# A change to a kernel

A Trainium2 kernel in Tile. Each change is traced through the code before it is run; then its result is given, and at the end why.

## The inputs

From the reference program:

~~~python
D_MODEL = 1024
BATCH = 1
SEQ = 1024
DEPTH = 1
DEC_BATCH = 8
DEC_SEQ = 1
PAST_LEN = 1024
PAGE_SIZE = 128
D_MIX = D_MODEL
ATTN_WIDTH = D_MIX // 2
POOL_WIDTH = D_MIX - ATTN_WIDTH
HEAD_DIM = 64
N_HEADS = ATTN_WIDTH // HEAD_DIM
KV_HEADS = 2
IDX_HEADS = 8
IDX_DIM = 64
TOPK_MAX = 256
Q_BLOCK = 128
POOL_WINDOWS = (2, 4, 8, 16)
POOL_GROUPS = len(POOL_WINDOWS)
POOL_GC = POOL_WIDTH // POOL_GROUPS
POOL_HIST = max(POOL_WINDOWS) - 1
EPS = 1e-6
N_PAGES = PAST_LEN // PAGE_SIZE
N_PHYS_PAGES = (DEC_BATCH * N_PAGES * 5) // 4
COLS = (ATTN_WIDTH, KV_HEADS * HEAD_DIM, KV_HEADS * HEAD_DIM, IDX_HEADS * IDX_DIM, IDX_DIM, IDX_HEADS,
        ATTN_WIDTH, POOL_WIDTH, POOL_WIDTH)
N_IN = sum(COLS)
SPLITS = tuple(int(s) for s in np.cumsum(COLS)[:-1])
kernel_name = 'hymba_dsa_pool_adaln_step'
_drawn_inputs = setup_inputs
def setup_inputs(seed: int = 0) -> dict:
    key = jax.random.key(seed)
    ks = jax.random.split(key, 20)
    f32 = jnp.float32
    nrm = lambda k, s, sc: jax.random.normal(k, s, f32) * sc
    perm = jax.random.permutation(ks[0], N_PHYS_PAGES)
    page_table = perm[:DEC_BATCH * N_PAGES].reshape(DEC_BATCH, N_PAGES).astype(jnp.int32)
    return {
        'x_prompt': nrm(ks[1], (BATCH, SEQ, D_MODEL), 1.0),
        'x_sample': nrm(ks[2], (DEC_BATCH, DEC_SEQ, D_MODEL), 1.0),
        'cache_k': nrm(ks[3], (DEPTH, N_PHYS_PAGES, PAGE_SIZE, KV_HEADS, HEAD_DIM), 1.0),
        'cache_v': nrm(ks[4], (DEPTH, N_PHYS_PAGES, PAGE_SIZE, KV_HEADS, HEAD_DIM), 1.0),
        'cache_kidx': nrm(ks[5], (DEPTH, N_PHYS_PAGES, PAGE_SIZE, IDX_DIM), 1.0),
        'state_pool': nrm(ks[6], (DEPTH, DEC_BATCH, POOL_HIST, POOL_WIDTH), 1.0),
        'page_table': page_table,
        'c_prompt': nrm(ks[7], (BATCH, D_MODEL), 1.0),
        'c_sample': nrm(ks[8], (DEC_BATCH, D_MODEL), 1.0),
        'norm_w': 1.0 + nrm(ks[9], (DEPTH, D_MODEL), 0.1),
        'w_ada': nrm(ks[10], (DEPTH, D_MODEL, 3 * D_MODEL), D_MODEL ** -0.5 * 0.5),
        'b_ada': nrm(ks[11], (DEPTH, 3 * D_MODEL), 0.02),
        'w_in': nrm(ks[12], (DEPTH, D_MODEL, N_IN), D_MODEL ** -0.5),
        'q_norm_w': 1.0 + nrm(ks[13], (DEPTH, HEAD_DIM), 0.1),
        'k_norm_w': 1.0 + nrm(ks[14], (DEPTH, HEAD_DIM), 0.1),
        'w_pool': nrm(ks[15], (DEPTH, POOL_GROUPS, POOL_GC, POOL_GC), POOL_GC ** -0.5),
        'pool_scale': 1.0 + nrm(ks[16], (DEPTH, POOL_WIDTH), 0.1),
        'w_out': nrm(ks[17], (DEPTH, D_MIX, D_MODEL), D_MIX ** -0.5),
    }
def setup_inputs(seed=0):
    import zlib
    import numpy as np
    out = dict(_drawn_inputs(seed))
    spreads = {}
    factors = {'cache_k': 4.874,
     'cache_v': 4.112,
     'cache_kidx': 4.588,
     'q_norm_w': 8.0,
     'pool_scale': 4.312}
    for name, (base, spread) in spreads.items():
        noise = np.random.default_rng([zlib.crc32(name.encode()), seed]).standard_normal(out[name].shape)
        drawn = base * np.exp(spread * noise) if base else spread * noise
        out[name] = __import__('jax').numpy.asarray(drawn.astype(out[name].dtype))
    for name, factor in factors.items():
        out[name] = (out[name] * factor).astype(out[name].dtype)
    return out
~~~

## The kernel

This version passes the check below. Parts that the changes do not touch are left out, as marked.

~~~python
from contextlib import ExitStack
import concourse.bass as bass
import concourse.tile as tile
from concourse import mybir
from concourse.masks import make_identity
from concourse._compat import with_exitstack
F32 = mybir.dt.float32
F32R = mybir.dt.float32r
BF16 = mybir.dt.bfloat16
F16 = mybir.dt.float16
I32 = mybir.dt.int32
I16 = mybir.dt.int16
U16 = mybir.dt.uint16
VLAG = 2
# ... lines 15 to 20 stand in the diff
LAG = 4
AF = mybir.ActivationFunctionType
ALU = mybir.AluOpType
AX = mybir.AxisListType
PSUM = bass.MemoryType.PSUM
P = 128
D = 1024
KT = D // P
S = 1024
NB = S // P
B = 8
N = S + B
# ... lines 33 to 36 left out
NPAGES = 8
CHUNKS = ((0, 344), (344, 344), (688, 344))
QCHUNKS = ((256, 388), (644, 388))
HEADS = 8
# ... lines 41 to 51 left out
):
# ... lines 53 to 73 left out
    const = ctx.enter_context(tc.tile_pool(name="const", bufs=1))
# ... lines 75 to 77 left out
    small = ctx.enter_context(tc.tile_pool(name="small", bufs=2))
    psb = ctx.enter_context(tc.tile_pool(name="psb", bufs=2, space=PSUM))
    pss = ctx.enter_context(tc.tile_pool(name="pss", bufs=2, space=PSUM))
    dram = ctx.enter_context(tc.tile_pool(name="dram", bufs=1, space=bass.MemoryType.DRAM))
    def row(name, dt=F32, n=N):
# ... lines 83 to 85 left out
    def s2k(name):
        return work.tile([P, 512], F32, tag="s2k", name=name, bufs=2)
# ... lines 88 to 91 left out
    def ps_small(name, shape=(P, 512), dt=F32):
        return pss.tile(list(shape), dt, tag="sm", name=name)
    side = [0]
    def ps_one(name, shape=(P, 512), dt=F32, tag="sb"):
        return pss.tile(list(shape), dt, tag=tag, name=name, bufs=1)
    def ps_side(name, shape=(P, 512), dt=F32):
        side[0] ^= 1
        return ps_one(name, shape, dt, ("sa", "sb")[side[0]])
    def ps_two(name, shape=(P, 512), dt=F32):
        return pss.tile(list(shape), dt, tag="sm", name=name)
# ... lines 102 to 104 left out
    def evac(out, in_):
        flip[0] ^= 1
        if flip[0]:
            nc.scalar.copy(out, in_)
        else:
            nc.vector.tensor_copy(out, in_)
    mm = nc.tensor.matmul
    queues = {}
    def beside(queue, gen, rate):
        queues.setdefault(queue, {"gens": [], "acc": 0.0})["gens"].append((gen, rate))
    def advance(q):
        gen, _ = q["gens"][0]
        for _ in gen:
            return
        q["gens"].pop(0)
    def late_load(dst, src):
        tc.keep_in_program_order(nc.sync.dma_start(dst, src))
    soon = []
    def tick():
        ready = soon[:]
        soon.clear()
        for f in ready:
            f()
        for q in queues.values():
            if q["gens"]:
                q["acc"] += q["gens"][0][1]
                while q["acc"] >= 1.0 and q["gens"]:
                    q["acc"] -= 1.0
                    advance(q)
    def lag(n):
        for _ in range(n):
            yield
    def pipeline(n, period, *stages):
        for t in range((n - 1) * period + max(o for o, _ in stages) + 1):
# ... lines 139 to 143 left out
    def drain(*names):
        for f in soon:
            f()
        soon.clear()
        for name in names:
            while queues.get(name, {"gens": []})["gens"]:
                advance(queues[name])
    ident = const.tile([P, P], F32, name="ident")
    make_identity(nc, ident)
# ... lines 153 to 166 left out
    nc.vector.memset(cmask[:, 0:P], 0.0)
    nc.gpsimd.affine_select(out=cmask[:, P:2 * P], in_=zero_b, pattern=[[-1, P]], compare_op=ALU.is_ge,
                            fill=MASKED, base=0, channel_multiplier=1)
    sel = const.tile([P, 9], F32, name="sel")
    nc.vector.tensor_tensor(sel, ident[:, 0:9], ident[:, 32:41], op=ALU.add)
    nc.vector.tensor_tensor(sel, sel, ident[:, 64:73], op=ALU.add)
    nc.vector.tensor_tensor(sel, sel, ident[:, 96:105], op=ALU.add)
    sel_p = const.tile([P, P], F32, name="sel_p")
    nc.vector.tensor_copy(sel_p, sel[:, 0:1].to_broadcast([P, P]))
    nhalf = const.tile([P, 24], F32, name="nhalf")
    nc.vector.memset(nhalf, -0.5)
    inv15 = const.tile([P, HIST], F32, name="inv15")
    nc.gpsimd.iota(inv15, pattern=[[1, HIST]], base=1, channel_multiplier=0,
                   allow_small_or_imprecise_dtypes=True)
    nc.vector.reciprocal(inv15, inv15)
    def rstd_of(out, ssq, n, d, parts=P):
        ms = small.tile([P, 16], F32, tag="ms", name="ms")[:parts, :n]
        y0 = small.tile([P, 16], F32, tag="y0", name="y0")[:parts, :n]
        t = small.tile([P, 16], F32, tag="yt", name="yt")[:parts, :n]
        nc.vector.tensor_scalar(ms, ssq, 1.0 / d, EPS, op0=ALU.mult, op1=ALU.add)
        nc.gpsimd.tensor_tensor(y0, ms, nhalf[:parts, :n], op=ALU.pow)
        def rest():
            nc.vector.tensor_tensor(t, y0, y0, op=ALU.mult)
            nc.vector.tensor_tensor(t, t, ms, op=ALU.mult)
            nc.vector.tensor_scalar(t, t, -0.5, 1.5, op0=ALU.mult, op1=ALU.add)
            nc.vector.tensor_tensor(out, y0, t, op=ALU.mult)
        return rest
    def rstd_steps(out, ssq, d):
# ... lines 195 to 199 left out
        yield from lag(6)
# ... lines 201 to 208 left out
    def load_ada(c0):
        t = wraw(f"ada{c0}")
        nc.sync.dma_start(t, w_ada_v[:, :, c0:c0 + P])
# ... lines 212 to 214 left out
    def load_w(name, pieces, split=True, queue=nc.sync):
        t = wraw(f"wr_{name}")
        o = 0
        for c0, n in pieces:
            tc.keep_in_program_order(queue.dma_start(t[:, :, o:o + n], w_in_v[:, :, c0:c0 + n]))
            o += n
        wraws[name] = t
        if split:
            split_w(name)
    def split_w(name, m=P, in_rows=False):
        t = wraws.pop(name)
        if in_rows:
            hi, lo = (row(f"w{x}_{name}", F32R, D).rearrange("p (k c) -> p k c", c=P) for x in "hl")
        else:
            hi = wst.tile([P, KT, P], F32R, tag="whi", name=f"wh_{name}")
            lo = wst.tile([P, KT, P], F32R, tag="wlo", name=f"wl_{name}")
        nc.scalar.copy(hi[:, :, :m], t[:, :, :m])
        nc.gpsimd.tensor_tensor(lo[:, :, :m], t[:, :, :m], hi[:, :, :m].bitcast(F32), op=ALU.subtract)
        wdone[name] = (hi, lo, m)
# ... lines 234 to 239 left out
    for i in range(NB):
        t = row(f"x{i}", n=D)
        nc.sync.dma_start(t, x_prompt[i * P:(i + 1) * P, :])
        xt.append(t)
# ... lines 244 to 251 left out
    def load_ada_rows(dt):
        ada_w[dt] = []
        for c0 in (dt * P, D + dt * P):
            t = row(f"ada{c0}", n=D).rearrange("p (k c) -> p k c", c=P)
# ... lines 256 to 265 left out
    ptab = const.tile([NPAGES, B], I32, name="ptab")
# ... lines 267 to 287 left out
        pt = ada_pt[dt]
# ... lines 289 to 310 left out
    def bank_set(name):
        pts = []
# ... lines 313 to 345 left out
    rest = rstds(0, 4)
# ... lines 347 to 353 left out
    rest = rstds(4, 5)
# ... lines 355 to 372 left out
    pxs = ps_small("pxs", (P, KT, B))
    for k in range(KT):
        nc.tensor.transpose(pxs[:, k, :], xs[:, k * P:(k + 1) * P], ident[0:B, 0:B])
    nc.vector.tensor_copy(xnTs, pxs)
    split_w("qi0")
    ada_ab(0)
    h_hi, h_lo, ht = [], [], {}
    def h_scaled(dt):
        ht[dt] = row(f"ht{dt}")
        nc.vector.scalar_tensor_tensor(ht[dt][:, 0:S], xT[dt], ada_A[:, dt, 0:1], scale_rows, op0=ALU.mult, op1=ALU.mult)
        nc.gpsimd.tensor_tensor(ht[dt][:, S:N], xnTs[:, dt, :], ada_A[:, dt, 1:9], op=ALU.mult)
        nc.gpsimd.tensor_tensor(ht[dt][:, S:N], ht[dt][:, S:N], ada_B[:, dt, 1:9], op=ALU.add)
    def h_upper(dt):
        h_hi.append(row(f"hh{dt}", F32R))
        nc.scalar.activation(h_hi[dt], ht[dt], AF.Identity, bias=ada_B[:, dt, 0:1])
    def h_lower(dt):
        h_lo.append(row(f"hl{dt}", F32R))
        nc.vector.scalar_tensor_tensor(h_lo[dt], ht.pop(dt), ada_B[:, dt, 0:1], h_hi[dt].bitcast(F32),
                                       op0=ALU.add, op1=ALU.subtract)
    def products(pt, w, k, c0, n):
        hi, lo, m = w
        for q, (wt, ht) in enumerate(((hi, h_hi), (hi, h_lo), (lo, h_hi))):
            mm(pt[:m, :n], wt[:, k, :m], ht[k][:, c0:c0 + n],
# ... lines 396 to 398 left out
    def project(name, chunks, consume, psums=None):
        w = wdone.pop(name)
        for ci, (c0, n) in enumerate(chunks):
            pt = (psums or ps_half)(f"pj_{name}{ci}")
            for k in range(KT):
                products(pt, w, k, c0, n)
                if k % 2:
                    tick()
            soon.append(lambda ci=ci, c0=c0, n=n, pt=pt: consume(ci, c0, n, pt[:w[2], :n]))
    QI, KI, Q, K, V, GA, U, GP = 768, 1280, 0, 512, 640, 1352, 1864, 2376
# ... lines 409 to 418 left out
    first = [("ki", pki[:, 0, :], CHUNKS[0]), ("ki", pki[:, 1, :], CHUNKS[1]), ("ki", ps_small("pj_ki2"), CHUNKS[2]),
             ("qi0", pqi[:, 0, :], QCHUNKS[0]), ("qi0", pqi[:, 1, :], QCHUNKS[1])]
    for dt in range(KT):
# ... lines 422 to 425 left out
        elif dt == 4:
            load_w("k", [(K, P)], split=False)
# ... lines 428 to 433 left out
        for i, (name, pt, (c0, n)) in enumerate(first):
            products(pt, wdone[name], dt, c0, n)
# ... lines 436 to 442 left out
    split_w("k")
    kiT = row("kiT")
    for (_, pt, (c0, n)), eng in zip(first[:3], (nc.scalar.copy, nc.vector.tensor_copy, nc.scalar.copy)):
        eng(kiT[0:72, c0:c0 + n], pt[0:72, :n])
    del wdone["ki"], wdone["qi0"]
    kih = row("kih", F32R, S)
    kil = row("kil", F32R, S)
    nc.scalar.copy(kih[0:64], kiT[0:64, 0:S])
    nc.scalar.copy(kih[64:128], kiT[0:64, 0:S])
    nc.vector.tensor_tensor(kil[0:64], kiT[0:64, 0:S], kih[0:64].bitcast(F32), op=ALU.subtract)
    nc.vector.tensor_tensor(kil[64:128], kiT[0:64, 0:S], kih[0:64].bitcast(F32), op=ALU.subtract)
    kidx_tok = row("kidx_tok", n=512).rearrange("p (b d) -> p b d", d=64)
    wtok = const.tile([P, NB, HEADS], F32, name="wtok")
    ki_s = const.tile([B, 64], F32, name="ki_s")
    wi_s = const.tile([B, HEADS], F32, name="wi_s")
# ... lines 458 to 479 stand in the diff
    def score_tile(b):
        if b == 2:
            sc = row("sc_24", n=S)
            score[2], score[4] = sc[:, 0:384], sc[:, 384:S]
        elif b != 4:
            score[b] = row(f"sc_{b}", n=S)[:, 0:(b + 1) * P]
        return score[b]
    def halves(L):
        return [(0, L)] if L <= 512 else [(0, L // 2), (L // 2, L // 2)]
    qis = {}
    def take_qi(i):
        stack = [rows.tile([P, 776], F32R, tag="row", name=f"qis{2 * i + s}") for s in range(2)]
        qis[i] = stack
        def take(ci, c0, n, pt):
            o = c0 - 256
            m = n if ci == 0 else n - B
            hi0, hi1 = stack[0][0:64, o:o + m], stack[1][64:128, o:o + m]
            nc.scalar.copy(hi0, pt[0:64, 0:m])
            nc.vector.tensor_tensor(stack[0][64:128, o:o + m], pt[0:64, 0:m], hi0.bitcast(F32), op=ALU.subtract)
            nc.scalar.copy(hi1, pt[64:128, 0:m])
            nc.vector.tensor_tensor(stack[1][0:64, o:o + m], pt[64:128, 0:m], hi1.bitcast(F32), op=ALU.subtract)
            if ci == 1:
                nc.vector.tensor_copy(qibd[0:64, :, 2 * i], pt[0:64, m:n])
# ... lines 503 to 510 stand in the diff
            n, nh = hv[0][1], len(hv)
            for s in range(2):
                h = 2 * i + s
                pt = ps_big(f"pi{b}_{h}")
                lhs = qis[i][s][:, (b - 2) * P:(b - 1) * P]
                for kk in (kih, kil):
                    for c, (l0, _) in enumerate(hv):
# ... lines 518 to 530 stand in the diff
        take0(ci, c0, n, pt[:, :n])
    amask = {0: cmask[:, P:2 * P], 1: cmask}
    for b in range(2, NB):
        amask[b] = const.tile([P, (b + 1) * P], BF16, name=f"amask{b}")
    def ordered_halves(hi, lo, src, sign):
        v = src.bitcast(I16).rearrange("p (n t) -> p n t", t=2)
        nc.vector.tensor_copy(hi, v[:, :, 1])
        nc.vector.tensor_copy(lo, v[:, :, 0].bitcast(U16))
# ... lines 539 to 544 left out
    def make_keys(b):
        L = (b + 1) * P
# ... lines 547 to 550 left out
        keys[b] = (k[:, o:o + L], k[:, o + L:o + 2 * L].bitcast(U16))
        yield from ordered_halves(*keys[b], score[b], junk_tile(f"sgn{b}", I16)[:, :L])
    masking = []
    def topk(blocks, act, start):
        nb = len(blocks)
        name = f"g{blocks[0]}"
        def st(n, dt=F32):
            return small.tile([P, 8], dt, tag=f"tk_{n}_{name}", name=f"{n}_{name}", bufs=1)[:, :nb]
        cnt, cand, prev, keep, least, H, low, ngt, need = (
            st(n) for n in ("cnt", "cand", "prev", "keep", "least", "H", "low", "ngt", "need"))
        def count(half, th, out, op=ALU.is_ge):
            for i, b in enumerate(blocks):
                L = (b + 1) * P
                if act:
                    junk = junk_tile(f"sg_{name}", tag="junka", bufs=1)
                    nc.scalar.activation(junk[:, :L], keys[b][half], AF.Sign, scale=-1.0, bias=th[:, i:i + 1],
                                         accum_out=out[:, i:i + 1])
                else:
                    junk = junk_tile(f"junk_{name}")
                    nc.vector.tensor_scalar(junk[:, :L], keys[b][half], th[:, i:i + 1], None,
# ... lines 571 to 582 left out
        yield from lag(start)
        for b in blocks:
            yield from make_keys(b)
            yield
        if act:
            for i, b in enumerate(blocks):
# ... lines 589 to 591 left out
        yield from search(0, H)
        if act:
# ... lines 594 to 597 left out
            for i, b in enumerate(blocks):
# ... lines 599 to 602 left out
        else:
            count(0, H, ngt, ALU.is_gt)
            yield
            nc.vector.tensor_tensor(least, least, ngt, op=ALU.subtract)
        for i, b in enumerate(blocks):
# ... lines 608 to 610 left out
        yield from search(1, low)
# ... lines 612 to 616 left out
        masking.append(name)
        for i, b in enumerate(blocks):
            L = (b + 1) * P
# ... lines 620 to 623 left out
            above = junk_tile(f"above{b}", F16)[:, :L]
            eq = junk_tile(f"eq{b}", F16)[:, :L]
            rank = junk_tile(f"rank{b}", F16)[:, :L]
# ... lines 627 to 643 left out
        masking.remove(name)
    rows_k = cache_k.rearrange("g (s t) d -> (g s) (t d)", t=8)
    rows_v = cache_v.rearrange("g (s t) d -> (g s) (t d)", t=8)
    rows_ki = cache_kidx.rearrange("g (s t) d -> (g s) (t d)", t=8)
# ... lines 648 to 654 stand in the diff
        nc.gpsimd.affine_select(out=expand, in_=expand, pattern=[[-1, P]], compare_op=ALU.is_ge,
                                fill=0.0, base=15, channel_multiplier=16)
# ... lines 657 to 664 stand in the diff
                                     in_offset=bass.IndirectOffsetOnAxis(ap=pidx[:, b:b + 1], axis=0))
    s_sc = const.tile([P, 9, B], F32, name="s_sc")
    s_m = const.tile([P, 9, B], F32, name="s_m")
    def s_bc(t):
        return t.unsqueeze(1).to_broadcast([P, 9, B])
    def sample_indexer():
        wis_bd = const.tile([B, B, HEADS], F32, name="wis_bd")
        nc.vector.tensor_tensor(wis_bd, ident[0:B, 0:B].unsqueeze(2).to_broadcast([B, B, HEADS]),
                                wi_s.unsqueeze(1).to_broadcast([B, B, HEADS]), op=ALU.mult)
        pw = ps_side("pwsb", (P, 64))
        mm(pw, ones_f[0:B, :], wis_bd.rearrange("p a b -> p (a b)"), start=True, stop=True)
# ... lines 676 to 680 left out
        p_ixn = ps_side("p_ixn", (B, B, HEADS))
        mm(p_ixn, ki_sT, qibd[0:64, :, 0:8], start=True, stop=True)
# ... lines 683 to 686 left out
        nc.vector.tensor_reduce(out=s_sc[0:B, 8, :], in_=rxn.rearrange("p (b h) -> p b h", h=HEADS), axis=AX.X,
# ... lines 688 to 697 left out
        def turn(b):
            pk[b] = ps_side(f"pkin{b}", (P, 4, P))
            for i in range(4):
                nc.tensor.transpose(pk[b][:, i, :], kin[b][:, i * P:(i + 1) * P], ident)
        def copy(b):
            kidT[b] = s2k(f"kidT{b}").rearrange("p (g d) -> p g d", d=P)
            nc.scalar.copy(kidT[b], pk[b])
        def dot(b):
            px[b] = ps_side(f"p_ix{b}", (P, NPAGES, HEADS))
            for i in range(4):
                mm(px[b][:, 2 * i:2 * i + 2, :], kidT[b][:, i, :],
                   qibd[:, b, :].rearrange("p (g h) -> p g h", g=2), start=True, stop=True)
        def weigh(b):
            rx[b] = small.tile([P, NPAGES, HEADS], F32, tag="s_rx", name=f"rx{b}")
            nc.vector.scalar_tensor_tensor(
                rx[b], px[b], 0.0, wsb[:, b * HEADS:(b + 1) * HEADS].unsqueeze(1).to_broadcast([P, NPAGES, HEADS]),
                op0=ALU.max, op1=ALU.mult)
            nc.vector.tensor_reduce(out=s_sc[:, 0:8, b], in_=rx[b], axis=AX.X, op=ALU.add)
        yield from pipeline(B, 2, (0, load), (5, turn), (6, copy), (8, dot), (9, weigh))
# ... lines 717 to 719 left out
    def sample_topk():
# ... lines 721 to 724 left out
        yield from ordered_halves(s_hi, s_lo, s_sc.rearrange("p g b -> p (g b)"), s_sg)
# ... lines 726 to 730 left out
        def total(flags, n):
            for _ in range(LAG):
                yield
            pt = ps_side("p_cnt", (P, n))
            for g in range(9):
                mm(pt, ones_b, flags[:, g], start=g == 0, stop=g == 8)
            yield
            return pt
        def search(src, t, base):
            nc.vector.memset(t, base)
            for shift in (13, 10, 7, 4, 1, 0):
# ... lines 742 to 749 left out
                pt = yield from total(fl.rearrange("p g j b -> p g (j b)"), n * B)
# ... lines 751 to 757 left out
        yield from search(s_hi, s_H, -32768.0)
        nc.vector.tensor_tensor(s_gt, s_hi, s_bc(s_H), op=ALU.is_gt)
        pt = yield from total(s_gt, B)
        nc.vector.tensor_copy(s_ngt, pt)
        nc.vector.tensor_tensor(s_least, s_least, s_ngt, op=ALU.subtract)
        nc.vector.tensor_tensor(s_eq, s_hi, s_bc(s_H), op=ALU.is_equal)
        nc.vector.tensor_tensor(s_lo, s_lo, s_eq, op=ALU.mult)
        yield from search(s_lo, s_low, 0.0)
        s_g2 = const.tile([P, 9, B], BF16, name="s_g2")
        nc.vector.tensor_tensor(s_g2, s_lo, s_bc(s_low), op=ALU.is_gt)
        pt = yield from total(s_g2, B)
        nc.vector.tensor_tensor(s_need, pt, s_ngt, op=ALU.add)
# ... lines 770 to 776 left out
        for _ in range(LAG):
            yield
        p_rk = ps_side("p_rk", (P, 2, B))
        mm(p_rk[:, 0, :], tri, s_row, start=True, stop=True)
        mm(p_rk[:, 1, :], ones_b, s_row, start=True, stop=True)
# ... lines 782 to 790 left out
    k_s = const.tile([B, P], F32, name="k_s")
    k_sT = const.tile([P, B], F32, name="k_sT")
    v_s = const.tile([B, P], F32, name="v_s")
    kv_dram = dram.tile([2, P, S], F32, name="kv_dram")
    def copy_out(dst):
        def take(ci, c0, n, pt):
            nc.scalar.copy(dst[:, c0:c0 + n], pt)
        return take
    def norm_k(pt, out, nblk, parts, name):
# ... lines 800 to 828 stand in the diff
            pb = ps_side(f"pkb{g}")
# ... lines 830 to 840 stand in the diff
        for g in range(2):
            pt = ps_two(f"pvt{g}", (P, 4, P))
            for i in range(4):
                b = 4 * g + i
                nc.tensor.transpose(pt[:, i, :], vTt[:, b * P:(b + 1) * P], ident)
            yield
            nc.scalar.copy(v_sb[:, 4 * g:4 * g + 4, :], pt)
        pt = ps_two("pvts", (B, P))
        nc.tensor.transpose(pt, vTt[:, S:N], ident)
        yield
        nc.scalar.copy(v_s, pt)
        yield from lag(2)
        nc.sync.dma_start(v_prompt.rearrange("(b p) d -> p b d", p=P), v_sb)
        nc.sync.dma_start(kv_dram[1], v_sb.rearrange("p b d -> p (b d)"))
# ... lines 855 to 883 stand in the diff
    late_load(hist, state_pool.rearrange("b t c -> (b t) c"))
    wp = const.tile([P, 4, P], F32, name="wp")
    late_load(wp, w_pool.rearrange("g c d -> c g d"))
    hsum = const.tile([P, 4, B], F32, name="hsum")
    up_out = row("up_out", n=512)[0:HIST + B]
    mix_dram = dram.tile([KT, P, N], F32, name="mix_dram")
    def history():
        late_load(pool_sample[:, 0:HIST - 1, :], state_pool[:, 1:HIST, :])
        p_hT = ps_two("p_hT", (P, 4, B * HIST))
        for g in range(4):
            nc.tensor.transpose(p_hT[:, g, :], hist[:, g * P:(g + 1) * P], ident[0:120, 0:120])
        yield
        for g, w in enumerate(POOL_WINDOWS):
# ... lines 897 to 901 left out
    def windows(g, u):
# ... lines 903 to 905 left out
        while d < w:
            nxt = row(f"ps{g}_{d}")
# ... lines 908 to 911 left out
            yield from lag(3)
        pooled[g] = cur
        nc.vector.tensor_tensor(cur[:, S:N], hsum[:, g, :], u[:, S:N], op=ALU.add)
        head = small.tile([P, HIST], F32, tag="phead", name=f"ph{g}")[:, 0:w - 1]
        nc.vector.tensor_tensor(head, cur[:, 0:w - 1], inv15[:, 0:w - 1], op=ALU.mult)
        nc.vector.scalar_tensor_tensor(cur[:, w - 1:N], cur[:, w - 1:N], 1.0 / w, u[:, w - 1:N],
                                       op0=ALU.mult, op1=ALU.subtract)
        nc.vector.tensor_tensor(cur[:, 0:w - 1], head, u[:, 0:w - 1], op=ALU.subtract)
        pt = ps_two(f"put{g}", (HIST + B, P))
        nc.tensor.transpose(pt, u[:, S - HIST:N], ident)
        yield
        nc.scalar.copy(up_out[:, g * P:(g + 1) * P], pt)
    def take_gp(g):
        def finish(ci, c0, n, sg):
            pq = ps_two(f"ppo{g}{ci}")
            mm(pq[:, :n], wp[:, g, :], pooled[g][:, c0:c0 + n], start=True, stop=True)
            yield
            t = t2k(f"pt{g}{ci}")
            nc.scalar.activation(t[:, :n], pq[:, :n], AF.Copy, scale=vT[:, 32 + g:33 + g])
            yield
            nc.gpsimd.tensor_tensor(sg[:, :n], sg[:, :n], t[:, :n], op=ALU.mult)
            yield from lag(2)
            nc.sync.dma_start(mix_dram[4 + g, :, c0:c0 + n], sg[:, :n])
        def take(ci, c0, n, pt):
            sg = t2k(f"sgp{g}{ci}")
            nc.scalar.activation(sg[:, :n], pt, AF.Silu)
            beside("pool", finish(ci, c0, n, sg), 1.0)
        return take
# ... lines 940 to 942 left out
    qbd = const.tile([P, B, HEADS], F32, name="qbd")
    nc.gpsimd.memset(qbd, 0.0)
    def take_q(j):
        qp[j] = row(f"qp{j}")
        sq = row(f"qsq{j}")
        def norms():
            yield from lag(2)
            pq = ps_two(f"pqs{j}", (P, NB + 4, 2))
            for b in range(NB):
                mm(pq[:, b, :], sq[:, b * P:(b + 1) * P], blk[:, 0:128:64], start=True, stop=True)
            mm(pq[:, NB:NB + 4, :].rearrange("p a b -> p (a b)"), blk, sq[:, S:N], start=True, stop=True)
            yield
            rs = small.tile([P, 24], F32, tag="qrs", name=f"qrs{j}")
            yield from rstd_steps(rs, pq.rearrange("p a b -> p (a b)"), 64)
            nc.vector.tensor_scalar(rq8[:, j].rearrange("p a b -> p (a b)"), rs[:, 0:16], 0.125, None, op0=ALU.mult)
            nc.vector.tensor_tensor(qbd[0:64, :, j], qp[j][0:64, S:N], rs[0:64, 16:24], op=ALU.mult)
            nc.vector.tensor_tensor(qbd[64:128, :, 4 + j], qp[j][64:128, S:N], rs[64:128, 16:24], op=ALU.mult)
        def take(ci, c0, n, pt):
            nc.scalar.activation(qp[j][:, c0:c0 + n], pt, AF.Copy, scale=qnw)
            nc.scalar.activation(sq[:, c0:c0 + n], pt, AF.Square)
            if ci == 2:
                beside("prep", norms(), 1.0)
        return take
    o_s = const.tile([P, B, HEADS], F32, name="o_s")
    def sample_attention():
        sl = const.tile([P, 9, 64], F32, name="sl")
        nc.gpsimd.memset(sl[:, 8, :], MASKED)
        slv = sl.rearrange("p g (b h) -> p g b h", h=HEADS)
# ... lines 971 to 974 left out
        def turn(i):
            b, g = divmod(i, 2)
            pk[i] = ps_one(f"pkn{b}{g}", (P, 4, P))
            for t in range(4):
                nc.tensor.transpose(pk[i][:, t, :], kn[b][:, (4 * g + t) * P:(4 * g + t + 1) * P], ident)
        def copy(i):
            knT[i] = s2k(f"knT{i}").rearrange("p (g d) -> p g d", d=P)
            nc.scalar.copy(knT[i], pk[i])
        def dot(i):
            ps[i] = ps_one(f"p_sl{i}", (P, 4, HEADS))
            for t in range(4):
                mm(ps[i][:, t, :], knT[i][:, t, :], qbd[:, i // 2, :], start=True, stop=True)
        def add_mask(i):
            b, g = divmod(i, 2)
            sc = slv[:, 4 * g:4 * g + 4, b, :]
            nc.vector.scalar_tensor_tensor(sc, ps[i], 0.125,
                                           s_m[:, 4 * g:4 * g + 4, b].unsqueeze(2).to_broadcast([P, 4, HEADS]),
# ... lines 992 to 994 left out
        yield from lag(3)
        for i in range(2 * B):
            turn(i)
            yield
            copy(i)
# ... lines 1000 to 1007 left out
        p_sn = ps_one("p_sn", (B, B, HEADS))
        mm(p_sn, k_sT, qbd, start=True, stop=True)
        yield from lag(HOP)
        nc.vector.scalar_tensor_tensor(sl[0:B, 8, :].rearrange("p (b h) -> p b h", h=HEADS), p_sn, 0.125,
                                       s_m[0:B, 8, :].unsqueeze(2).to_broadcast([B, B, HEADS]),
                                       op0=ALU.mult, op1=ALU.add)
        mx1 = const.tile([P, 64], F32, name="mx1")
        nc.vector.tensor_reduce(out=mx1, in_=sl.rearrange("p g n -> p n g"), axis=AX.X, op=ALU.max)
        vn = {}
        def load_v(b):
            vn[b] = page_tile(f"vn{b}", S)
            load_pages(vn[b], rows_v, b)
        load_v(0)
        load_v(1)
        yield from lag(HOP)
        pt = ps_one("p_mxT", (64, P))
        nc.tensor.transpose(pt, mx1, ident)
        yield from lag(HOP)
# ... lines 1026 to 1029 left out
        yield from lag(HOP)
        pmx = ps_one("p_mx", (P, 64))
        mm(pmx, mx3, ident[0:64, 0:64], start=True, stop=True)
        yield from lag(HOP)
        nc.vector.tensor_tensor(sl, sl, pmx.unsqueeze(1).to_broadcast([P, 9, 64]), op=ALU.subtract)
        yield from lag(HOP)
        nc.scalar.activation(sl, sl, AF.Exp)
        yield from lag(HOP)
        sm1 = const.tile([P, 64], F32, name="sm1")
        nc.vector.tensor_reduce(out=sm1, in_=sl.rearrange("p g n -> p n g"), axis=AX.X, op=ALU.add)
        yield from lag(HOP)
        psm = ps_one("p_sm", (P, 64))
        mm(psm, ones_f, sm1, start=True, stop=True)
        yield from lag(HOP)
        rsm = const.tile([P, 64], F32, name="rsm")
        nc.vector.reciprocal(rsm, psm)
        po = {}
        def times_v(b):
            po[b] = ps_one(f"p_so{b}", (P, HEADS))
            for t in range(8):
                mm(po[b], vn[b][:, t * P:(t + 1) * P], slv[:, t, b, :], start=t == 0, stop=False)
            mm(po[b], v_s, slv[0:B, 8, b, :], start=False, stop=True)
        def out(b):
            nc.vector.tensor_tensor(o_s[:, b, :], po[b], rsm[:, b * HEADS:(b + 1) * HEADS], op=ALU.mult)
        def more(b):
            if b + 2 < B:
                load_v(b + 2)
        for b in range(B):
            times_v(b)
            yield from lag(HOP - 1)
            out(b)
            more(b)
            yield
            yield
    wo = {}
    def load_wo(half, kp):
        cols = slice(half * 512, half * 512 + 512)
        t = wst.tile([P, 2, 512], F32, tag="wraw", name=f"wo{half}{kp}", bufs=4)
        if kp < 2:
            for i in range(2):
                for s_ in range(2):
# ... lines 1071 to 1080 left out
        nc.scalar.copy(hi, t)
        nc.gpsimd.tensor_tensor(lo, t, hi.bitcast(F32), op=ALU.subtract)
        wo[half, kp] = (hi, lo)
    ksst = []
    def stack_k():
        khT = row("khT2", n=S)
        nc.sync.dma_start(khT, kv_dram[0])
        yield from lag(4)
        for kv in range(2):
            hi, lo = (row(f"ks{kv}{w}", F32R, S) for w in "hl")
            ksst.append((hi, lo))
            own = slice(64 * kv, 64 * kv + 64)
            for r in (own, slice(64 - 64 * kv, 128 - 64 * kv)):
                nc.scalar.copy(hi[r, :], khT[own, :])
                yield from lag(2)
                nc.gpsimd.tensor_tensor(lo[r, :], khT[own, :], hi[own, :].bitcast(F32), op=ALU.subtract)
                yield
    qst = {}
    def stack_q(j):
        qst[j] = [row(f"qst{j}{s}", F32R, S) for s in range(2)]
        for c in (slice(0, 512), slice(512, S)):
            for s, st in enumerate(qst[j]):
                r, oth = slice(64 * s, 64 * s + 64), slice(64 - 64 * s, 128 - 64 * s)
                nc.scalar.copy(st[r, c], qp[j][r, c])
                yield
                yield
                nc.gpsimd.tensor_tensor(st[oth, c], qp[j][r, c], st[r, c].bitcast(F32), op=ALU.subtract)
    mix = {}
    def take_ga(j):
        def take(ci, c0, n, pt):
            sg = t2k(f"sga{j}{ci}")
            nc.scalar.activation(sg[:, :n], pt, AF.Silu)
            def store():
                yield from lag(2)
                nc.sync.dma_start(mix_dram[j, :, c0:c0 + n], sg[:, :n])
            beside("pool", store(), 1.0)
        return take
# ... lines 1118 to 1120 left out
    beside("smp", sample_indexer(), 1.0)
    beside("smp", sample_topk(), 1.0)
    for b in (7, 6, 5, 2, 4, 3):
        dg = score[b][:, b * P:(b + 1) * P]
        nc.gpsimd.affine_select(out=dg, in_=dg, pattern=[[-1, P]], compare_op=ALU.is_ge,
                                fill=NEG, base=0, channel_multiplier=1)
    beside("top7", topk((7, 6), True, 0), TOP)
    beside("top5", topk((5, 2), False, S5), TOP)
    beside("top6", topk((4, 3), False, S6), TOP)
    beside("prep", history(), 1.0)
    def cols(name):
        i = int(name[-1])
        if name[:-1] == "u":
            return [(U + i * P, P)]
        if name[:-1] == "gp":
            return [(GP + i * P, P)]
        c0 = Q if name[:-1] == "q" else GA
        return [(c0 + 64 * i, 64), (c0 + 256 + 64 * i, 64)]
    gates = []
    def gate_rows():
        gate_p, gate_s = row("gate_p", n=D), row("gate_s", n=D)[0:B]
        gates.extend((gate_p, gate_s))
        for i in range(4):
            c0 = i * 2 * P
# ... lines 1145 to 1174 left out
    for o, name in enumerate(order):
# ... lines 1176 to 1186 left out
        else:
            if i == 0:
                drain("prep", "pool")
# ... lines 1190 to 1197 left out
    drain("pool", "top7", "top5", "top6", "gate", "smp", "stack")
# ... lines 1199 to 1216 left out
    def logits(j, m, bq, s):
        if (j, m) not in sums:
            sums[j, m] = small.tile([P, 2, 2], F32, tag="rs", name=f"rs{j}{m}", bufs=3)
        b = 2 * m + bq
        L = (b + 1) * P
        hv = halves(L)
        nh, n = len(hv), hv[0][1]
        pt = ps_big(f"pl{j}{b}{s}")
# ... lines 1225 to 1229 left out
        nc.vector.tensor_tensor_reduce(out=pr[:, 0:L].rearrange("p (c n) -> p c n", c=nh), in0=pt[:, 0:nh, :n],
                                       in1=amask[b].rearrange("p (c n) -> p c n", c=nh),
                                       scale=1.0, scalar=-3.0e38, op0=ALU.add, op1=ALU.max, accum_out=mx)
# ... lines 1233 to 1237 left out
    pTs, po, rsx = {}, {}, {}
    def turn(j, m, k):
        nk = 2 * m + 2
        pt = ps_small(f"pT{j}{m}{k}", (P, 2, 2 * P))
# ... lines 1242 to 1248 left out
        if k == 0:
            rs = sums[j, m]
# ... lines 1251 to 1285 left out
    def emit(j, upto):
        nonlocal emitted
        while emitted < min(len(items), upto):
            jn, mn, bq, s = items[emitted]
            if jn != j and (bq, s) == (0, 0):
                drain("aux")
# ... lines 1292 to 1311 left out
    drain("aux")
    split_mix(3, nc.gpsimd)
    drain("smp")
# ... lines 1315 to 1330 left out
        pt = ps_small(f"py{b}{half}")
# ... lines 1332 to 1338 left out
        pt = ps_side(f"pys{half}")
# ... lines 1340 to 1365 left out
def kernel(**inputs):
# ... lines 1367 to 1371 left out
    for name in _INS:
        a = np.ascontiguousarray(inputs[name])
        arrays[f"in_{name}_dram"] = a
        args.append(nc.dram_tensor(f"in_{name}_dram", a.shape, mybir.dt.from_np(a.dtype), kind="ExternalInput").ap())
    for i, shape in enumerate(_OUTS):
        args.append(nc.dram_tensor(f"out_{i}_dram", shape, F32, kind="ExternalOutput").ap())
# ... lines 1378 to 1381 left out
~~~

## The check

Each version is built for the chip and then run in the instruction-level simulator with its race detector on. The run must end, and the outputs must be finite and agree with the reference within bounds. A version can fail by a data race, a semaphore race, a deadlock, NaN or inf, wrong values, a read of memory that it has not written, or a refusal by the build. The simulator fills memory that was never written with NaN and refuses most reads of bytes that still belong to an earlier tile. Tile gives a tile its slot at its first write; tiles of one tag take their slots in the order in which the code first writes them, while other ready work may be reordered; a deadlock over slots is found when the kernel is built.

## Change 1, to the kernel above

~~~diff
--- before.py
+++ after.py
@@ -15,6 +15,7 @@
 AHEAD = 1
 HOP = 2
 TOP = 0.5
+SCORE = 1.4
 S5 = 4
 S6 = 8
 SMP = 1.0
@@ -458,22 +459,27 @@
     ki_sT = const.tile([64, B], F32, name="ki_sT")
     wscale = float((HEADS * 64) ** -0.5)
     def indexer_keys():
+        pts = []
         for g in range(2):
             pt = ps_side(f"pkit{g}", (P, 4, P))
             for i in range(4):
                 b = 4 * g + i
                 nc.tensor.transpose(pt[:, i, 0:72], kiT[0:72, b * P:(b + 1) * P], ident[0:72, 0:72])
+            pts.append(pt)
+            yield
+        for g, pt in enumerate(pts):
             nc.vector.tensor_scalar(wtok[:, 4 * g:4 * g + 4, :], pt[:, :, 64:72], wscale, None, op0=ALU.mult)
-            nc.scalar.copy(kidx_tok[:, 4 * g:4 * g + 4, :], pt[:, :, 0:64])
-            yield
+            nc.vector.tensor_copy(kidx_tok[:, 4 * g:4 * g + 4, :], pt[:, :, 0:64])
+        yield
         pt = ps_side("pkits", (B, 72))
         nc.tensor.transpose(pt, kiT[0:72, S:N], ident[0:72, 0:72])
+        nc.vector.tensor_copy(ki_sT, kiT[0:64, S:N])
+        yield
         nc.scalar.copy(ki_s, pt[:, 0:64])
-        nc.vector.tensor_copy(ki_sT, kiT[0:64, S:N])
-        nc.vector.tensor_scalar(wi_s, pt[:, 64:72], wscale, None, op0=ALU.mult)
+        nc.scalar.activation(wi_s, pt[:, 64:72], AF.Copy, scale=wscale)
         nc.sync.dma_start(kidx_prompt.rearrange("(b p) d -> p b d", p=P), kidx_tok)
+        yield
         nc.sync.dma_start(kidx_sample, ki_s)
-        yield
     qibd = const.tile([P, B, 16], F32, name="qibd")
     nc.gpsimd.memset(qibd, 0.0)
     score = {}
@@ -503,8 +509,11 @@
                 nc.vector.tensor_copy(qibd[64:128, :, 8 + 2 * i], pt[0:64, m:n])
                 nc.vector.tensor_copy(qibd[0:64, :, 2 * i + 1], pt[64:128, m:n])
                 nc.vector.tensor_copy(qibd[64:128, :, 9 + 2 * i], pt[64:128, m:n])
+                beside("score", indexer(i), SCORE)
         return take
     def indexer(i):
+        yield from lag(2)
+        add = []
         for b in range(2, NB):
             L = (b + 1) * P
             hv = halves(L)
@@ -518,13 +527,18 @@
                         mm(pt[:, c, :n], lhs, kk[:, l0:l0 + n], start=kk is kih, stop=kk is kil)
                 r = page_tile(f"r{b}_{h}", S)
                 nc.scalar.activation(r[:, 0:L].rearrange("p (c n) -> p c n", c=nh), pt[:, 0:nh, :n], AF.Relu)
-                sb = score_tile(b) if h == 0 else score[b]
-                if h == 0:
-                    nc.vector.tensor_scalar(sb[:, 0:L], r[:, 0:L], wtok[:, b, h:h + 1], 0.0, op0=ALU.mult, op1=ALU.add)
-                else:
-                    nc.vector.scalar_tensor_tensor(sb[:, 0:L], r[:, 0:L], wtok[:, b, h:h + 1], sb[:, 0:L],
-                                                   op0=ALU.mult, op1=ALU.add)
+                def weigh(b=b, h=h, L=L, r=r):
+                    sb = score_tile(b) if h == 0 else score[b]
+                    if h == 0:
+                        nc.vector.tensor_scalar(sb[:, 0:L], r[:, 0:L], wtok[:, b, h:h + 1], 0.0, op0=ALU.mult, op1=ALU.add)
+                    else:
+                        nc.vector.scalar_tensor_tensor(sb[:, 0:L], r[:, 0:L], wtok[:, b, h:h + 1], sb[:, 0:L],
+                                                       op0=ALU.mult, op1=ALU.add)
+                if add:
+                    add.pop()()
+                add.append(weigh)
                 yield
+        add.pop()()
     take0 = take_qi(0)
     for ci in range(2):
         _, pt, (c0, n) = first[3 + ci]
@@ -648,7 +662,7 @@
     pidx = const.tile([P, B], I32, name="pidx")
     def page_rows():
         ptab_f = const.tile([NPAGES, B], F32, name="ptab_f")
-        tc.keep_in_program_order(nc.vector.tensor_copy(ptab_f, ptab))
+        nc.vector.tensor_copy(ptab_f, ptab)
         expand = const.tile([NPAGES, P], F32, name="expand")
         nc.gpsimd.affine_select(out=expand, in_=ones_f[0:NPAGES, :], pattern=[[1, P]], compare_op=ALU.is_ge,
                                 fill=0.0, base=0, channel_multiplier=-16)
@@ -657,8 +671,10 @@
         sub = const.tile([P, B], I32, name="sub")
         nc.gpsimd.iota(sub, pattern=[[0, B]], base=0, channel_multiplier=1)
         nc.vector.tensor_scalar(sub, sub, 15, None, op0=ALU.bitwise_and)
+        yield from lag(2)
         p_pt = ps_side("p_pt", (P, B))
         mm(p_pt, expand, ptab_f, start=True, stop=True)
+        yield
         nc.vector.scalar_tensor_tensor(pidx, p_pt, 16.0, sub, op0=ALU.mult, op1=ALU.add)
     def load_pages(dst, src, b):
         nc.gpsimd.indirect_dma_start(out=dst, out_offset=None, in_=src,
@@ -800,29 +816,34 @@
         n = nblk * P
         sq = t2k(f"ksq_{name}")
         nc.scalar.activation(sq[:parts, :n], pt, AF.Square)
+        yield
         ss = small.tile([P, 16], F32, tag="kss", name=f"kss_{name}")[:parts, :2 * nblk]
         nc.vector.tensor_reduce(out=ss, in_=sq[:parts, :n].rearrange("p (g d) -> p g d", d=64), axis=AX.X, op=ALU.add)
         rs = small.tile([P, 16], F32, tag="krs", name=f"krs_{name}")[:parts, :2 * nblk]
-        rstd_of(rs, ss, 2 * nblk, 64, parts=parts)()
+        rest = rstd_of(rs, ss, 2 * nblk, 64, parts=parts)
+        yield
+        rest()
         ov = out.rearrange("p (g d) -> p g d", d=64)
         nc.vector.tensor_tensor(ov, pt.rearrange("p (g d) -> p g d", d=64),
                                 rs.unsqueeze(2).to_broadcast([parts, 2 * nblk, 64]), op=ALU.mult)
         nc.vector.tensor_tensor(ov, ov, knw[:parts].unsqueeze(1).to_broadcast([parts, 2 * nblk, 64]), op=ALU.mult)
+        yield
     def norm_keys():
+        yield
         khat = row("khat", n=S)
         khT = row("khT", n=S)
         pt = ps_side("pkts", (B, P))
         nc.tensor.transpose(pt, kT[:, S:N], ident)
-        norm_k(pt, k_s, 1, B, "s")
+        yield
+        yield from norm_k(pt, k_s, 1, B, "s")
         nc.sync.dma_start(k_sample, k_s)
         for g in range(2):
             pt = ps_side(f"pkt{g}")
             for i in range(4):
                 b = 4 * g + i
                 nc.tensor.transpose(pt[:, i * P:(i + 1) * P], kT[:, b * P:(b + 1) * P], ident)
-            norm_k(pt, khat[:, g * 512:(g + 1) * 512], 4, P, f"{g}")
-            yield
-            yield
+            yield
+            yield from norm_k(pt, khat[:, g * 512:(g + 1) * 512], 4, P, f"{g}")
         nc.sync.dma_start(k_prompt.rearrange("(b p) d -> p b d", p=P), khat.rearrange("p (b d) -> p b d", d=P))
         yield
         for g in range(2):
@@ -830,11 +851,12 @@
             for i in range(4):
                 b = 4 * g + i
                 nc.tensor.transpose(pb[:, i * P:(i + 1) * P], khat[:, b * P:(b + 1) * P], ident)
+            yield
             nc.scalar.copy(khT[:, g * 512:(g + 1) * 512], pb)
-            yield
-        nc.sync.dma_start(kv_dram[0], khT)
         pt = ps_side("pktsb", (P, B))
         nc.tensor.transpose(pt, k_s, ident[0:B, 0:B])
+        nc.sync.dma_start(kv_dram[0], khT)
+        yield
         nc.vector.tensor_copy(k_sT, pt)
     def values(vTt):
         v_sb = row("v_sb", n=S).rearrange("p (b d) -> p b d", d=P)
@@ -855,29 +877,25 @@
         nc.sync.dma_start(v_sample, v_s)
         yield
     beside("prep", indexer_keys(), 1.0)
-    load_w("qi1", [(QI + P, P)])
+    load_w("qi1", [(QI + P, P)], split=False)
     kT = row("kT")
+    def soon_split(name, n):
+        yield from lag(n)
+        split_w(name)
+    beside("weights", soon_split("qi1", 4), 1.0)
     project("k", CHUNKS, copy_out(kT), ps_small)
-    drain("prep")
-    page_rows()
     beside("prep", norm_keys(), 1.0)
-    beside("score", indexer(0), 1.6)
-    load_w("qi2", [(QI + 2 * P, P)])
-    project("qi1", QCHUNKS, take_qi(1), ps_small)
-    drain("score", "prep")
-    beside("score", indexer(1), 1.6)
-    load_w("qi3", [(QI + 3 * P, P)])
-    project("qi2", QCHUNKS, take_qi(2), ps_small)
-    drain("score")
-    beside("score", indexer(2), 1.6)
-    load_w("v", [(V, P)])
-    project("qi3", QCHUNKS, take_qi(3), ps_small)
-    drain("score")
-    beside("score", indexer(3), 1.1)
-    load_w("u0", [(U, P)])
+    beside("prep", page_rows(), 1.0)
+    for i in range(1, 4):
+        name, c0 = (f"qi{i + 1}", QI + (i + 1) * P) if i < 3 else ("v", V)
+        load_w(name, [(c0, P)], split=False)
+        beside("weights", soon_split(name, 3), 1.0)
+        project(f"qi{i}", QCHUNKS, take_qi(i), ps_small)
+    load_w("u0", [(U, P)], split=False)
+    beside("weights", soon_split("u0", 4), 1.0)
     vTt = row("vTt")
     project("v", CHUNKS, copy_out(vTt), ps_small)
-    drain("score")
+    drain("score", "prep", "weights")
     load_w("u1", [(U + P, P)], split=False)
     beside("prep", values(vTt), 1.0)
     hist = row("hist", n=512)[0:B * HIST]
~~~

### Trace

1. The hunks, in order.
 - `SCORE = 1.4`: a rate for the "score" queue.
 - `indexer_keys`: both `pkit` tiles (PSUM tags "sa"/"sb") are filled over two trips. `wtok` and `kidx_tok` are written on the third, both by VectorE. `ki_s` and `wi_s` move to ScalarE, and the stores move later.
 - `take_qi`: at `ci == 1` it calls `beside("score", indexer(i), SCORE)`.
 - `indexer`: starts with `lag(2)`. The weighing of each head is deferred one trip through `add`.
 - `page_rows`: becomes a generator, and `keep_in_program_order` is dropped from the `ptab_f` copy.
 - `norm_k`/`norm_keys`: more yields.
 - Main sequence: weight splits run through a "weights" queue, and the drains between projections go. `drain("prep")` before `indexer(0)` goes with them.

2. PSUM sides. `ps_side` alternates sb, sa and has one slot per tag. Do the two tiles in `pts` block the third? Trips 1 and 2 fill one side each. Trip 3 issues the four VectorE reads of both. Only trip 4 asks for `pkits`, so the readers of the older tile precede the new writer in program order and the slot frees. The "prep" generators run one after another, so `norm_keys` and `page_rows` start after `indexer_keys` ends. This closes.

3. New operands. `nc.scalar.activation(wi_s, pt[:, 64:72], AF.Copy, scale=wscale)` reads fp32 PSUM and writes SBUF; ScalarE may do both, and the scale is a float immediate. `nc.vector.tensor_copy(kidx_tok..., pt[:, :, 0:64])` has one PSUM input. The Trainium skill bars only a second PSUM tensor input on VectorE. Legal.

4. Weights. Is `wdone["qi1"]` there when `project("qi1")` pops it? `soon_split("qi1", 4)` splits on its fifth trip. `project("k")` has three chunks with four ticks each, 12 ticks, so it is done. `qi2`, `qi3` and `v` need four trips out of the 8 ticks of a two-chunk projection. `u0` needs five of 12, and "weights" is drained after. Closed.

5. Page rows. `pidx` is written inside "prep", and `drain("score", "prep", "weights")` finishes it before "smp" is begun. The `ptab_f` copy still precedes the matmul that reads it, and Tile tracks that edge. Closed.

6. Norms. `rest = rstd_of(...)`, a yield, then `rest()`: the tiles ms, y0 and t have two slots each, and no other `rstd_of` call in the printed "prep" sequence falls between. `k_s` is written by `norm_k(pt, k_s, ...)` before `k_sample` is stored, and `yield from` completes it. `khT` is copied in both halves before `kv_dram[0]` is stored. Closed.

7. Backlog. An indexer takes 2 lag trips, 12 head trips and a closing one. Indexer 0 begins at the first tick of `project("k")`; 12 ticks at 1.4 give 16 trips, so it ends there. Indexer 1 is queued at the first tick of `project("qi2")`, whose 8 ticks give about 11 trips, so it runs on while `qis[2]` is written. More "row" tiles are live than before. The number of slots of `rows` stands in left-out lines, so no deadlock can be derived.

8. Deferred weighing. `weigh` binds b, h, L and r as defaults, so the late call uses its own tile. `score_tile(b)` is called only for h == 0, in indexer 0, which runs before indexer 1 in the same queue. Thus `score[b]` exists for later heads. The last weigh is called after the loop. Closed as to indices.

9. Who writes `wtok` before `weigh` reads it? Formerly `indexer_keys` had run to its end within the 12 ticks of `project("k")`, with `drain("prep")` behind them, before `beside("score", indexer(0), 1.6)`. That drain is removed. Now `take0(ci, ...)` runs straight after its definition, and at `ci == 1` it enters "score" in `queues`. `beside("prep", indexer_keys(), 1.0)` stands far below. A dict keeps insertion order, so `for q in queues.values()` visits "score" before "prep", on the printed lines.

10. By hand through `project("k")`.
 - Tick 1: score acc 1.4, one trip (lag 1), 0.4 left. Prep trip 1: transposes for g = 0.
 - Tick 2: acc 1.8, one trip (lag 2), 0.8 left. Prep trip 2: transposes for g = 1.
 - Tick 3: acc 2.2, two trips. Score trip 3 does b = 2, h = 0: matmuls, Relu, `add` empty, append, yield. Score trip 4 does h = 1, then `add.pop()()` calls `weigh(2, 0)`: `tensor_scalar(sb, r, wtok[:, 2, 0:1], ...)`. Only after that does prep trip 3 write `wtok[:, 0:4, :]`.

 So the read of `wtok` is traced ahead of its first write, and `wtok` is a `const` tile whose only printed writer is that `tensor_scalar`.

11. Could something close it? Tile takes dependencies from traced order, so the later write becomes write-after-read and is held behind the reader instead of feeding it. The two lags would have sufficed if "prep" were visited first, since its third trip would then precede score trip 4 in tick 3. That needs a "prep" key created in left-out lines earlier in the kernel; none is printed. The tick loop itself has no other guard. The outcome differs by one position in the dict.

12. Weighing. PSUM sides, weights, norms and operands close, while row slots cannot be settled. The one fault that follows from printed lines is certain on every schedule: head 0 of block 2 takes its per-partition scalar from `wtok` before any instruction has written it. The simulator should refuse that read before NaN can travel to an output. What remains open is an unseen earlier "prep" entry that would turn the order round. The forecast is a read of unwritten memory.

Verdict before the run: it reads memory that it has not written, or goes out of bounds (chance of passing: 30 in 100).

### Result

The version read memory that it had not written, or went out of bounds.

~~~text
RuntimeError: Attempt to read data for sbuf tensor wtok_777 (id: 126) accessed memory that's uninitialized
~~~

## Trying a fix

Steps 9 and 10 found this fault: the `wtok` of `wtok_777` in the message is the tile that `weigh(2, 0)` reads. Queueing `indexer_keys()` before `take0` makes "prep" the earlier key, so tick 3 writes `wtok` first, and the change's pacing stays.

~~~diff
--- before.py
+++ after.py
@@ -540,4 +540,5 @@
                 yield
         add.pop()()
+    beside("prep", indexer_keys(), 1.0)
     take0 = take_qi(0)
     for ci in range(2):
@@ -877,5 +878,4 @@
         nc.sync.dma_start(v_sample, v_s)
         yield
-    beside("prep", indexer_keys(), 1.0)
     load_w("qi1", [(QI + P, P)], split=False)
     kT = row("kT")
~~~

In tick 3 the third "prep" trip writes both halves of `wtok` before score trip 4 calls `weigh(2, 0)`; every later read follows. The generator is only queued earlier, so no tile is added. The first fault may have hidden a shortage of "row" slots, since indexers now overlap later projections, or of page tiles, since each `r` lives one trip longer. Those counts are not printed, which holds the chance down. Chance of passing: 77 in 100.

The patched version passed the check.

The pass confirms that queueing `indexer_keys()` ahead of `take0` cures the fault: the write of `wtok` is now traced first. The forecast was wrong that the first fault may have hidden a shortage of slots: a deadlock over slots is found when the kernel is built, and change 1 had been built before its read failed in the simulator. Only the new trace order of the patch could still have made one, and it did not. Nothing of the change is given up, though the order rests on a dict position. A longer lag before the first head in `indexer` is another place to mend. The patched version was not run on a chip.

## Why change 1 failed

The rule comes from the code and the message: Tile orders accesses as traced, so a read traced before its first writer gets unwritten bytes, and the later write waits behind the read instead of feeding it. In the passing kernel `project("k")`, whose ticks ran `indexer_keys` to its end, and `drain("prep")` stood before `beside("score", indexer(0), 1.6)`.

A chip would be harmed too: head 0 of block 2 would be weighted by whatever bytes lay there. That follows from the code; not run.

The trace in hindsight. The forecast was right, by the real cause, and steps 9 and 10 decided it. One detail of step 1 is false: `ki_s` does not move to ScalarE, since `nc.scalar.copy(ki_s, pt[:, 0:64])` is an unchanged line of the diff; only `wi_s` moves there. It does not bear on the fault. Two points leaned on unseen lines. Steps 9 to 12 assumed that no left-out line creates a "prep" entry before "score"; the message makes that likely true. Step 7 left the row slots open; the failing run reached a simulated read, so the build found no slot deadlock, and the patched version passed.

To carry over. When a drain between a producer generator and its consumer is removed, list the queues in the order of their first `beside` call and count trips by hand to see whether the write is traced before the read.
